# Modulated layers with attention, gated convolution, linear recurrence and squared-ReLU MLP

A Trainium2 kernel in raw Bass, and a series of changes to it. Each change is traced through the code, then its result is given.

The kernel takes 256 or 512 tokens, kept as eight chunks in `X`, through the stages L0, L1, M0, KV and M1, each step being a norm, a weight unit, an attention or a recurrence. The sync queue loads raw weights into four slots. The scalar engine copies them to `whi`, the vector engine writes the remainder to `wlo`, and the tensor engine multiplies into two alternating `PM` buffers. The scalar and vector engines evacuate the results, many of them through scratch `T`, four slots of 512 columns where the pool engine works too, and attention holds its tiles in `Ps`, `PTs` and `st8`. Order comes from named semaphores: `tick` and `link` number the increments, `at` looks a number up from a first build, and `C.last` is the newest increment of the block being traced.

## The inputs

The reference program's inputs, by name, type and shape:

~~~text
x: float32 [1, 256, 1024]
c: float32 [1, 1024]
ctx: float32 [1, 256, 1024]
c_ctx: float32 [1024]
w_ada: float32 [2, 1024, 6144]
b_ada: float32 [2, 6144]
norm1_g: float32 [2, 1024]
norm2_g: float32 [2, 1024]
w_in: float32 [2, 1024, 2048]
a_ws: float32 [2, 4, 128, 128]
a_bs: float32 [2, 4, 128]
b_qnorm: float32 [2, 64]
b_knorm: float32 [2, 64]
b_sink: float32 [2, 8]
c_qnorm: float32 [2, 32]
c_knorm: float32 [2, 32]
c_lam: float32 [2, 4, 32]
c_subln: float32 [2, 64]
w_out: float32 [2, 1024, 1024]
w_up: float32 [2, 1024, 5632]
conv_w: float32 [2, 3, 1, 5632]
conv_b: float32 [2, 5632]
w_down: float32 [2, 2816, 1024]
c_2: float32 [1, 1024]
ada_w_2: float32 [2, 1024, 6144]
ada_b_2: float32 [2, 6144]
norm1_g_2: float32 [2, 1024]
norm2_g_2: float32 [2, 1024]
mlp_w1_2: float32 [2, 1024, 4096]
mlp_w2_2: float32 [2, 4096, 1024]
lru_w_in_2: float32 [1, 1024, 2816]
lru_conv_w_2: float32 [1, 4, 1408]
lru_conv_b_2: float32 [1, 1408]
lru_gate_a_w_2: float32 [1, 16, 88, 88]
lru_gate_a_b_2: float32 [1, 1408]
lru_gate_x_w_2: float32 [1, 16, 88, 88]
lru_gate_x_b_2: float32 [1, 1408]
lru_lambda_2: float32 [1, 1408]
lru_w_out_2: float32 [1, 1408, 1024]
kv_norm_g_2: float32 [1024]
kv_ada_w_2: float32 [1024, 2048]
kv_ada_b_2: float32 [2048]
kv_w_2: float32 [1024, 2048]
k_norm_g_2: float32 [64]
attn_w_q_2: float32 [1, 1024, 1024]
q_norm_g_2: float32 [1, 64]
rel_bias_2: float32 [1, 16, 257]
attn_w_o_2: float32 [1, 1024, 1024]
~~~

## The kernel

This version passes the check below. Parts that the changes do not touch are left out, as marked.

~~~python
from contextlib import ExitStack
import math
import numpy as np
import concourse.bass as bass
from concourse import mybir
F32 = mybir.dt.float32
F32R = mybir.dt.float32r
ALU = mybir.AluOpType
ACT = mybir.ActivationFunctionType
AX = mybir.AxisListType.X
P = 128
D = 1024
KD = D // P
SEQ = 256
CTX = 256
FF = 2816
NFF = FF // P
HALF = NFF // 2
LW = 1408
NL = LW // P
LB = 88
FF2 = 4096
EPS = 1e-6
NEG = -1e30
UMAX = 2048
RAW, SPLIT = 4, 3
AUXN = 3
HEADS_B = [0, 4, 1, 5, 2, 6, 3, 7]
ROWS = {}
# ... lines 30 to 37 left out
NROW = _n
NVEC = 26
CTXV = 8
FEAT = {}
# ... lines 42 to 46 left out
NFEAT = _n
CONST = {"ident": 0, "ones": 128, "mask": 256, "cb": 512, "sb": 640, "cc": 768, "sc": 832}
NCONST = 896
# ... lines 50 to 56 left out
GATES = gate_tiles()
GATE_UNITS = [list(range(a, min(a + 2, NL))) for a in range(0, NL, 2)]
MODTYPE = ["shift", "scale", "gate", "shift", "scale", "gate"]
def vec_base(stage):
    return {"L0": 0, "L1": 6, "M0": 12, "KV": 18, "M1": 20}[stage]
def make_units():
    u = []
    def add(kind, st, idx, kt, cols, T, **more):
        u.append(dict(kind=kind, st=st, idx=idx, kt=kt, cols=cols, T=T, i=len(u), **more))
    for l in range(2):
        T = 512 if l == 0 else 256
# ... lines 68 to 85 left out
    def mlp(st):
        for h in range(2):
            for n in range(8):
                add("w1", st, h * 8 + n, KD, 256, 256)
            for n in range(KD):
                add("w2", st, h * KD + n, 16, 128, 256)
# ... lines 92 to 100 left out
UNITS = make_units()
NU = len(UNITS)
def first_of(kind, st):
    return next(u["i"] for u in UNITS if u["kind"] == kind and u["st"] == st)
# ... lines 105 to 139 left out
PROGRAM = make_program()
FEEDS = {("out", "L0"): 1, ("down", "L0"): 2, ("out", "L1"): 3, ("down", "L1"): 4, ("lout", "M0"): 5,
         ("w2", "M0"): 6, ("out", "M1"): 8}
FIRST_HALF = {"down": KD, "w2": KD}
def fed_norm(u):
    n = FEEDS.get((u["kind"], u["st"]))
    if n is None or u["idx"] < FIRST_HALF.get(u["kind"], 0):
        return None
    return n
def chunks_of(u):
    if u["kind"] == "out":
        return [2 * u["idx"], 2 * u["idx"] + 1]
    return [u["idx"] % KD]
# ... lines 153 to 170 left out
ADA_AT = ada_plan()
ADA_FIRST = list(range(8))
REDUCE_AT = [[a // 2 for a in (ADA_AT[i - 1] if i else []) if a % 2] for i in range(NU)]
# ... lines 174 to 180 left out
RAW_ORDER = raw_order()
RAW_AT = {key: n for n, key in enumerate(RAW_ORDER)}
# ... lines 183 to 202 left out
class Counts:
    def __init__(self, known, sems):
        self.known, self.sems, self.seen, self.n = known, sems, {}, {}
    def tick(self, name, key, by=1):
        self.n[name] = self.n.get(name, 0) + by
        assert (name, key) not in self.seen, (name, key)
        self.seen[name, key] = self.n[name]
        self.last = self.sems[name], self.n[name]
        return self.sems[name], by
    def link(self, name):
        self.n[name] = self.n.get(name, 0) + 1
        self.last = self.sems[name], self.n[name]
        return self.sems[name], 1
    def has(self, name, key):
        return (name, key) in self.known
    def at(self, name, key):
        if not self.known:
            return self.sems[name], 1
        return self.sems[name], self.known[name, key]
    def note(self, name, key, value):
        self.seen[name, key] = value
    def noted(self, name, key):
        return self.known.get((name, key), 0)
SEMAPHORES = ["small", "x_in", "hi", "lo", "raw_used", "unit", "pm_act", "pm_dve", "aux", "aux_act", "aux_dve",
              "silu_c", "adasum", "mod", "sq", "sumsq", "sd", "rinv", "xr", "hmod", "hhi", "hlo", "xres",
              "zsq", "zss", "zsd", "z", "ztr", "vcopy", "gel", "avn", "mixm", "othi", "otlo",
              "negm", "p", "pt_act", "pt_dve", "ptr", "pv", "snk", "snkx", "o", "ocs", "ocss", "ocsd", "ocn",
              "cv1", "cvd", "silu", "prod", "ghi", "glo", "lg", "lx", "lxd", "lr", "la", "lm", "ls", "lh", "cstdma", "rowsdma", "mixdma", "biasdma",
              "act_chain", "dve_chain", "pool_chain", "outd", "prep", "prepa"]
def build(nc, A, known):
    with ExitStack() as stack:
        sems = {n: stack.enter_context(nc.semaphore("s_" + n)) for n in SEMAPHORES}
        raw_in = [stack.enter_context(nc.semaphore(f"s_raw{n}")) for n in range(RAW)]
        C = Counts(known, sems)
        tick, at = C.tick, C.at
        cursor = [16512]
        def sb(name, cols, dt=F32, offset=None):
            if offset is None:
                offset = cursor[0]
                cursor[0] += -(-cols * 4 // 32) * 32
            return nc.alloc_sbuf_tensor_at(name, [P, cols], dt, offset=offset)
# ... lines 244 to 247 left out
        X = sb("X", KD * 512)
        Hhi = sb("Hhi", KD * 512, F32R)
        Hlo = sb("Hlo", KD * 512, F32R)
        T = sb("T", 4 * 512)
# ... lines 252 to 256 left out
        QT = sb("QT", 9 * 512, F32, reg0 + 8192)
# ... lines 258 to 261 left out
        GT = sb("GT", NL * 256, F32, reg0)
        XR = sb("XR", NL * 256, F32, reg0 + NL * 1024)
        LA = sb("LA", NL * 256, F32, reg0 + 2 * NL * 1024)
        LU = sb("LU", NL * 256, F32, reg0 + 3 * NL * 1024)
# ... lines 266 to 281 left out
        PM = stack.enter_context(nc.psum_tensor("PM", [P, 2, 1024], F32))
        PX = stack.enter_context(nc.psum_tensor("PX", [P, AUXN, 512], F32))
        PO = stack.enter_context(nc.psum_tensor("PO", [P, 512], F32))
        ident = cst[:, 0:128]
        ones = cst[:, 128:256]
        def fcol(name, n):
            return feat[:, FEAT[name] + n:FEAT[name] + n + 1]
        def row(name, l):
            a, w = ROWS[name, l]
            return rows[:, a:a + w]
        def modc(v, who, k):
            n = v * 16 + who * 8 + k
            return mod[:, n:n + 1]
        def slot_raw(n, size):
            return raw[:, (n % RAW) * UMAX:(n % RAW) * UMAX + size]
        def wslot(buf, i, size, off=0):
            a = (i % SPLIT) * UMAX + off
            return buf[:, a:a + size]
        def usize(u):
            return u["kt"] * u["cols"]
        def raw_ready(eng, key):
            n = RAW_AT[key]
            eng.wait_ge(raw_in[n % RAW], 16 * (n // RAW + 1))
        def pm(i, a, n):
            return PM[:, i % 2, a:a + n]
        def aux(key, a=0, n=512):
            b = C.noted("bank", key)
            return PX[:, b, a:a + n]
        def view(ap, pattern, **k):
            return ap.rearrange(pattern, **k)
        def bcast(ap, shape):
            return ap.to_broadcast(shape)
        def tslot(n, w=512):
            return T[:, n * 512:n * 512 + w]
        def heads(u):
            l = int(u["st"][1]) if u["st"][0] == "L" else 0
            return {"bq0": (64, 4, "bq", "b"), "bq1": (64, 4, "bq", "b"), "bkv": (64, 2, "bk", "b"), "cq": (32, 8, "cq", "c"),
                    "ck": (32, 8, "ck", "c"), "k": (64, 4, "k2", None), "q": (64, 4, "q2", None)}[u["kind"]] + (l,)
        def qk_halves(u):
            return {"bq0": [0, 1], "bq1": [2, 3], "bkv": [4], "cq": [5, 6], "ck": [7, 8]}.get(u["kind"]) or \
                [2 * u["idx"], 2 * u["idx"] + 1]
        def zbuf(u):
            n = u["i"] % 2
            if u["st"][0] == "L":
                return zu[:, n * 1024:n * 1024 + 256 * u["nt"]]
            return zu2[:, n * 512:n * 512 + 512]
        def is_qk(u):
            return u["kind"] in ("bq0", "bq1", "bkv", "cq", "ck", "k", "q")
        def rinv_of(n, W):
            return tslot(2) if W == 512 else X[:, 7 * 512 + 256:8 * 512]
        def moving(u):
            if u["kind"] in ("down", "w2"):
                return Ghi, Glo, u["T"]
            if u["st"] == "L1" and u["idx"] < 8 and u["kind"] not in ("out", "up", "down"):
                return Hhi, Hlo, 512
            return Hhi, Hlo, u["T"]
        def ptiles(st):
            base, w = (zu, 512) if st != "M1" else (zu2, 256)
            return ([base[:, n * w:(n + 1) * w] for n in range(2)], [base[:, (2 + n) * w:(3 + n) * w] for n in range(2)])
        def stat(what, g, a=0, n=8):
            o = what * 16 + (g % 2) * 8
            return st8[:, o + a:o + a + n]
        NEGM, DEN, SNK, REC = range(4)
        NTOK = {"L0": 4, "L1": 2, "M1": 2}
# ... lines 346 to 351 left out
        def _(sp):
            sp.dma_start(feat[:, :], A["feat"]).then_inc(*tick("small", "feat", 16))
            sp.dma_start(X[:, :], A["x0"]).then_inc(*tick("x_in", 0, 16))
            for n, (what, k) in enumerate(RAW_ORDER):
                if n >= RAW:
                    sp.wait_ge(*at("raw_used", n - RAW))
                if what == "ada":
                    src, size = A["ada"][k], UMAX
                else:
                    u = UNITS[k]
                    size = usize(u)
                    src = A[{"L": "wl", "M": "wm", "K": "wm"}[u["st"][0]] + f"_{size}"][A["place"][k]]
                sp.dma_start(slot_raw(n, size), src).then_inc(raw_in[n % RAW], 16)
            for c in range(KD):
                sp.wait_ge(*at("xres", ("M1", "last", c)))
                sp.dma_start(A["out"][:, c, :], X[:, c * 512:c * 512 + 256]).then_inc(*tick("outd", c, 16))
            sp.wait_ge(*at("outd", KD - 1))
        def pool_prod(pool, u):
            i, W = u["i"], u["T"]
            g, val = tslot(2 * (i % 2), W), tslot(2 * (i % 2) + 1, W)
            pool.wait_ge(*at("silu", i))
            pool.wait_ge(*at("cvd", (i, 1)))
            pool.tensor_tensor(g, g, val, ALU.mult).then_inc(*tick("prod", i))
        @block.gpsimd
        def _(pool):
            pool.dma_start(cst[:, :], A["cst"]).then_inc(*tick("cstdma", 0, 16))
            pool.dma_start(rows[:, :], bass.AP.partition_broadcast(A["rows"], P)).then_inc(*tick("rowsdma", 0, 16))
            def load_mix(l):
                pool.dma_start(wsT[:, :], A["wsT"][l]).then_inc(*tick("mixdma", ("wsT", l), 16))
                for hh in range(2):
                    src = A["abs"][l, hh]
                    pool.dma_start(bsb[64 * hh:64 * hh + 64, :], bass.AP.partition_broadcast(src, 64))\
                        .then_inc(*tick("mixdma", ("bs", l, hh), 16))
            load_mix(0)
            for step in PROGRAM:
                if step[0] == "norm":
                    _, n, st, W = step
                    v = vec_base(st) + (3 if n in (1, 3, 5, 8) else 0)
                    if step[1] == 2:
                        pool.wait_ge(*at("unit", first_of("bq0", "L1") - 1))
                        load_mix(1)
                    if n == 6:
                        pool.wait_ge(*at("unit", first_of("k", "KV") - 1))
                        src = A["bias"]
                        pool.dma_start(view(bias2[:, :], "p (h k) -> p h k", h=16), src).then_inc(*tick("biasdma", 0, 16))
                    pool.wait_ge(*at("mod", v + 1))
                    for k in range(KD):
                        pool.wait_ge(*at("xr", (n, k)))
                        for who in range(W // 256):
                            t = tslot(k % 2)[:, who * 256:who * 256 + 256]
                            ins = pool.tensor_scalar(t, t, modc(v + 1, who, k), modc(v, who, k), ALU.mult, ALU.add)
                        ins.then_inc(*tick("hmod", (n, k)))
                if step[0] == "unit":
                    u = UNITS[step[1]]
                    i = u["i"]
                    if u["kind"] == "up" and u["idx"] % HALF > 0:
                        pool_prod(pool, UNITS[i - 1])
                    if u["kind"] == "down" and u["idx"] % KD == 0:
                        pool_prod(pool, UNITS[i - 1])
        @block.scalar
        def _(act):
            def link(ins):
                ins.then_inc(*C.link("act_chain"))
                act.wait_ge(*C.last)
            def split_hi(i):
                if i >= NU:
                    return
                u = UNITS[i]
                raw_ready(act, ("w", i))
                if i >= SPLIT:
                    act.wait_ge(*at("unit", i - SPLIT))
                act.activation(wslot(whi, i, usize(u)), slot_raw(RAW_AT["w", i], usize(u)), ACT.Copy)\
                    .then_inc(*tick("hi", i))
            def squares(n, chunks, W):
                for k in chunks:
                    if n:
                        act.wait_ge(*at("xres", (n, k)))
                    else:
                        act.wait_ge(*at("x_in", 0))
                    if k >= 2:
                        act.wait_ge(*at("sumsq", (n, k - 2)))
                    act.activation(tslot(2 + k % 2, W), X[:, k * 512:k * 512 + W], ACT.Square).then_inc(*tick("sq", (n, k)))
            act.wait_ge(*at("small", "feat"))
            act.activation(silc[:, :], feat[:, FEAT["c"]:FEAT["c"] + 24], ACT.Silu).then_inc(*tick("silu_c", 0))
            act.wait_ge(*at("prep", "lam"))
            act.activation(view(lamt[:, :], "p (l c) -> p l c", l=2)[:, :, 2:4], view(lamt[:, :], "p (l c) -> p l c", l=2)[:, :, 0:2],
                           ACT.Exp).then_inc(*tick("prepa", "lam"))
            act.wait_ge(*at("prep", "lru"))
            act.activation(lk[:, 2 * NL:3 * NL], lk[:, NL:2 * NL], ACT.Exp, scale=-1.0).then_inc(*tick("prepa", "lru"))
            squares(0, range(KD), 512)
            def ffn_stage2(u):
                i, W = u["i"], u["T"]
                g = tslot(2 * (i % 2), W)
                act.wait_ge(*at("cvd", (i, 0)))
                act.activation(g, g, ACT.Silu).then_inc(*tick("silu", i))
            def ffn_stage3(u):
                i, W = u["i"], u["T"]
                k = u["idx"] % HALF
                act.wait_ge(*at("prod", i))
                act.activation(Ghi[:, k * W:(k + 1) * W], tslot(2 * (i % 2), W), ACT.Copy).then_inc(*tick("ghi", i))
            def evac(u):
                i, W, kind = u["i"], u["T"], u["kind"]
                act.wait_ge(*C.last)
                if is_qk(u):
                    d, g, _, _, _ = heads(u)
                    nt, w = u["nt"], (128 if kind == "bkv" else 256)
                    act.wait_ge(*at("unit", i))
                    src = view(pm(i, 0, nt * 256), "p (t c) -> p t c", t=nt)
                    dst = view(T[:, 0:nt * w], "p (t c) -> p t c", t=nt)
                    act.activation(dst, src[:, :, 0:w], ACT.Square).then_inc(*tick("zsq", i))
                    if kind == "bkv":
                        act.activation(view(vt[:, :], "p (t c) -> p t c", t=4)[:, 0:nt, 256:384], src[:, :, 128:256], ACT.Copy)\
                            .then_inc(*tick("vcopy", i))
                    act.wait_ge(*at("zss", i))
                    n = nt * g
                    act.activation(zst[:, 32:32 + n], zst[:, 0:n], ACT.Sqrt, scale=1.0 / d, bias=eps[:, :]).then_inc(*tick("zsd", i))
                elif kind == "cv":
                    nt = u["nt"]
                    act.wait_ge(*at("unit", i))
                    act.activation(view(vt[:, :], "p (t c) -> p t c", t=4)[:, 0:nt, 384:640],
                                   view(pm(i, 0, nt * 256), "p (t c) -> p t c", t=nt), ACT.Copy).then_inc(*tick("pm_act", i))
                elif kind == "v":
                    n = u["idx"] - 4
                    act.wait_ge(*at("unit", i))
                    act.activation(view(VT2[:, :], "p (t c) -> p t c", t=2)[:, :, n * 256:n * 256 + 256],
                                   view(pm(i, 0, 512), "p (t c) -> p t c", t=2), ACT.Copy).then_inc(*tick("pm_act", i))
                elif kind == "av":
                    nt = u["nt"]
# ... lines 480 to 524 left out
                    r, g = tslot(2 * (i % 2)), tslot(2 * (i % 2) + 1)
                    if u["idx"] % 8 >= 2:
                        act.wait_ge(*at("glo", i - 2))
                    act.activation(view(r, "p (c t) -> p c t", c=2), view(pm(i, 0, 1024), "p (c t) -> p c t", c=2)[:, :, 0:256],
                                   ACT.Relu).then_inc(*tick("pm_act", i))
                    act.wait_ge(*at("pm_act", i))
                    act.activation(g, r, ACT.Square).then_inc(*tick("silu", i))
                    act.wait_ge(*at("silu", i))
                    k = u["idx"] % 8
                    act.activation(Ghi[:, k * 512:k * 512 + 512], g, ACT.Copy).then_inc(*tick("ghi", i))
                n = fed_norm(u)
                if n is not None:
                    squares(n, chunks_of(u), 512 if u["st"] == "L0" or n == 2 else 256)
            def attn(st):
                tiles = attention_tiles(st)
                Ps, PTs = ptiles(st)
                nt = NTOK[st]
                if st != "M1":
                    for j in range(2):
                        for tp in range(nt // 2):
                            act.wait_ge(*at("mixm", (st, j, tp)))
                            W = 128 * nt
                            act.activation(Hhi[:, j * W + tp * 256:j * W + tp * 256 + 256], tslot((j * 2 + tp) % 2, 256), ACT.Copy)\
                                .then_inc(*tick("othi", (st, "a", j, tp)))
                for n in range(len(tiles) + 4):
                    act.wait_ge(*C.last)
                    if n < len(tiles):
                        x = tiles[n]
                        g = groups[st, x["grp"]]
                        act.wait_ge(*at("negm", (st, n)))
                        if n >= 2:
                            act.wait_ge(*at("aux", ("T", st, n - 2)))
                        dst = Ps[n % 2][:, 0:x["nk"]]
                        src = dst if st == "M1" else aux(("S", st, n), 0, x["nk"])
                        ins = act.activation(dst, src, ACT.Exp, bias=stat(NEGM, g, x["slot"], 1),
                                             accum_out=stat(DEN, g, x["slot"], 1))
                        ins.then_inc(*tick("p", (st, n)))
                        if x["slot"] == 7 and x["grp"][0] == "b":
                            act.wait_ge(*at("snk", (st, n)))
                            act.activation(stat(SNK, g), stat(SNK, g), ACT.Exp).then_inc(*tick("snkx", (st, n)))
                    if 1 <= n <= len(tiles) and (n - 1) % 2 == 0:
                        x = tiles[n - 1]
                        act.wait_ge(*at("aux", ("T", st, n - 1)))
                        if n - 1 >= 2:
                            act.wait_ge(*at("pv", (st, n - 3)))
                        act.activation(PTs[(n - 1) % 2][:, 0:x["nk"]], aux(("T", st, n - 1), 0, x["nk"]), ACT.Copy)\
                            .then_inc(*tick("aux_act", ("T", st, n - 1)))
                    if n >= 4 and tiles[n - 4]["slot"] == 7 and tiles[n - 4]["grp"][0] != "c":
                        x = tiles[n - 4]
                        key = ("OT", st, x["grp"])
                        act.wait_ge(*at("aux", key))
                        c0 = 2 if st != "M1" else 4 * x["grp"][2]
                        W = 128 * nt
                        dst = view(Hhi[:, c0 * W:(c0 + 4) * W], "p (c t) -> p c t", c=4)[:, :, x["t"] * 128:x["t"] * 128 + 128]
                        act.activation(dst, view(aux(key), "p (c t) -> p c t", c=4), ACT.Copy).then_inc(*tick("othi", key))
                if st != "M1":
# ... lines 581 to 586 left out
                    W = 128 * nt
# ... lines 588 to 592 left out
            def root(n, W):
                act.wait_ge(*at("sumsq", (n, 7)))
                act.activation(rinv_of(n, W), PO[:, 0:W], ACT.Sqrt, scale=1.0 / D, bias=eps[:, :]).then_inc(*tick("sd", n))
# ... lines 596 to 608 left out
                    prev = UNITS[first_of("out", step[1]) - 1]
                    attn(step[1])
                elif step[0] == "lsplit":
                    act.wait_ge(*at("unit", first_of("lgate", "M0") - 1))
                    for j in range(NL):
                        act.wait_ge(*at("lxd", j))
                        act.activation(Hhi[:, j * 256:j * 256 + 256], XR[:, j * 256:j * 256 + 256], ACT.Copy).then_inc(*tick("hhi", ("x", j)))
                elif step[0] == "lscan":
                    act.wait_ge(*at("lm", 0))
                    act.activation(XR[:, :], XR[:, :], ACT.Sqrt, scale=-1.0).then_inc(*tick("ls", 0))
                    for j in range(NL):
                        act.wait_ge(*at("lh", j))
                        act.activation(Hhi[:, j * 256:j * 256 + 256], LU[:, j * 256:j * 256 + 256], ACT.Copy).then_inc(*tick("hhi", ("y", j)))
                else:
                    u = UNITS[step[1]]
                    i = u["i"]
                    up_before = u["kind"] in ("up", "down") and UNITS[i - 1]["kind"] == "up"
                    if up_before:
                        ffn_stage2(UNITS[i - 1])
                    split_hi(i + 2)
                    if up_before:
                        ffn_stage3(UNITS[i - 1])
                    evac(u)
        @block.vector
        def _(dve):
            def link(ins):
                ins.then_inc(*C.link("dve_chain"))
                dve.wait_ge(*C.last)
            def split_lo(i):
                if i >= NU:
                    return
                u = UNITS[i]
                dve.wait_ge(*at("hi", i))
                n = RAW_AT["w", i]
                dve.tensor_tensor(wslot(wlo, i, usize(u)), slot_raw(n, usize(u)), wslot(whi, i, usize(u)).bitcast(F32), ALU.subtract)\
                    .then_inc(*tick("raw_used", n))
            def ada(a):
                hv, part = a // 2, a % 2
                v = hv // 2
                who_c = 0 if v < 12 else 2
                n = RAW_AT["ada", a]
                raw_ready(dve, ("ada", a))
                if part == 0 and hv >= 2:
                    dve.wait_ge(*at("aux", ("ada", hv - 2)))
                for k in range(4):
                    w = slot_raw(n, UMAX)[:, k * 512:k * 512 + 512]
                    kk = part * 4 + k
                    for who in range(2 if v < CTXV else 1):
                        s = silc[:, (who_c + who) * 8 + kk:(who_c + who) * 8 + kk + 1]
                        dst = acc[:, (hv % 2) * 1024 + who * 512:(hv % 2) * 1024 + who * 512 + 512]
                        if kk == 0:
                            ins = dve.tensor_scalar(dst, w, s, None, ALU.mult)
                        else:
                            ins = dve.scalar_tensor_tensor(out=dst, in0=w, scalar=s, in1=dst, op0=ALU.mult, op1=ALU.add)
                        last = k == 3 and who == (1 if v < CTXV else 0)
                        if last:
                            ins.then_inc(*tick("raw_used", n))
                        else:
                            ins.then_inc(*C.link("dve_chain"))
                    dve.wait_ge(*C.last)
            def ada_done(hv):
                v, half = hv // 2, hv % 2
                key = ("ada", hv)
                dve.wait_ge(*at("aux", key))
                nw = 2 if v < CTXV else 1
                base = {0: 0, 1: 6, 2: 12, 3: 18, 4: 20}[0 if v < 6 else 1 if v < 12 else 2 if v < 18 else 3 if v < 20 else 4]
                kind = MODTYPE[v - base]
                dst = view(mod[:, v * 16:v * 16 + 16], "p (w k) -> p w k", w=2)[:, 0:nw, half * 4:half * 4 + 4]
                srcv = view(aux(key, 0, 8), "p (w k) -> p w k", w=2)[:, 0:nw, :]
                bia = feat[:, FEAT["bada"] + v * 8 + half * 4:FEAT["bada"] + v * 8 + half * 4 + 4].unsqueeze(1).to_broadcast([P, nw, 4])
                ins = dve.tensor_tensor(dst, srcv, bia, ALU.add)
                if kind == "scale":
                    norm = {1: 0, 4: 1, 7: 2, 10: 3, 13: 4, 16: 5, 19: 6, 21: 7, 24: 8}[v]
                    ins.then_inc(*tick("aux_dve", key))
                    dve.wait_ge(*at("aux_dve", key))
                    g = feat[:, FEAT["norm"] + norm * 8 + half * 4:FEAT["norm"] + norm * 8 + half * 4 + 4].unsqueeze(1).to_broadcast([P, nw, 4])
                    ins = dve.scalar_tensor_tensor(out=dst, in0=dst, scalar=1.0, in1=g, op0=ALU.add, op1=ALU.mult)
                    ins.then_inc(*tick("mod", v if half else ("half", v)))
                else:
                    ins.then_inc(*tick("aux_dve", key))
            def mod_ready(v):
                return at("aux_dve", ("ada", 2 * v + 1))
            dve.memset(eps[:, :], EPS).then_inc(*tick("prep", "eps"))
            dve.wait_ge(*at("rowsdma", 0))
            dve.wait_ge(*at("cstdma", 0))
# ... lines 694 to 728 left out
            def head_norm(u):
# ... lines 730 to 756 left out
                for t in range(2):
# ... lines 758 to 760 left out
                    for h in range(2):
                        dve.tensor_tensor(ss[:, :, :, h, :], zz[:, :, :, 1 - h, :],
                                          sn[:, :, h, :].unsqueeze(1).to_broadcast([P, g, 2, f]), ALU.mult)\
                            .then_inc(*C.link("dve_chain"))
                dve.wait_ge(*C.last)
                for t in range(2):
                    zg = view(z[:, t * 256:t * 256 + w], "p (g d) -> p g d", d=d)
                    ins = dve.tensor_tensor(zg, zg, cst[:, ct + t * d:ct + (t + 1) * d].unsqueeze(1).to_broadcast([P, g, d]), ALU.mult)
                    ins.then_inc(*C.link("dve_chain"))
                dve.wait_ge(*C.last)
                zx = view(z[:, 0:512], "p (t c) -> p t c", t=2)[:, :, 0:w]
                dve.tensor_tensor(zx, zx, view(sw, "p (t c) -> p t c", t=2), ALU.add).then_inc(*tick("z", i))
# ... lines 773 to 782 left out
            def residual(u):
# ... lines 784 to 791 left out
                for m, c in enumerate(cs):
                    for who in range(W // 256):
# ... lines 794 to 799 left out
                        elif lastw and final:
                            ins.then_inc(*tick("xres", (st, "last", c)))
                        elif lastw and m == len(cs) - 1:
                            ins.then_inc(*tick("pm_dve", i))
                            dve.wait_ge(*at("pm_dve", i))
            def evac(u):
                i, W, kind = u["i"], u["T"], u["kind"]
                dve.wait_ge(*C.last)
                if is_qk(u):
                    head_norm(u)
                elif kind == "av":
                    nt = u["nt"]
                    dve.wait_ge(*at("zsq", i))
                    dve.reduce_sum(zst[:, 0:4 * nt], view(T[:, 0:nt * 256], "p (g d) -> p g d", d=64), AX).then_inc(*tick("zss", i))
                    dve.wait_ge(*at("zsd", i))
                    link(dve.reciprocal(zst[:, 64:64 + 4 * nt], zst[:, 32:32 + 4 * nt]))
                    v4 = view(view(vt[:, :], "p (t c) -> p t c", t=4)[:, 0:nt, 0:256], "p t (g d) -> p t g d", d=64)
                    r4 = view(zst[:, 64:64 + 4 * nt], "p (t g) -> p t g", t=nt).unsqueeze(3).to_broadcast([P, nt, 4, 64])
                    dve.tensor_tensor(v4, v4, r4, ALU.mult).then_inc(*tick("avn", i))
                elif kind in ("out", "down", "lout", "w2"):
                    residual(u)
                    return
                elif kind == "up":
                    l, j = int(u["st"][1]), u["idx"]
                    ns = W // 256
                    for part in range(2):
                        n = j + part * NFF
                        dve.wait_ge(*at("cv1", (i, part)))
                        ps = view(pm(i, part * 512, W), "p (s t) -> p s t", s=ns)
                        y = view(tslot(2 * (i % 2) + part, W), "p (s t) -> p s t", s=ns)
                        link(dve.scalar_tensor_tensor(out=y[:, :, 1:256], in0=ps[:, :, 0:255], scalar=fcol("cw", (l * 3 + 0) * 44 + n),
                                                      in1=y[:, :, 1:256], op0=ALU.mult, op1=ALU.add))
                        dve.scalar_tensor_tensor(out=y[:, :, 0:255], in0=ps[:, :, 1:256], scalar=fcol("cw", (l * 3 + 2) * 44 + n),
                                                 in1=y[:, :, 0:255], op0=ALU.mult, op1=ALU.add).then_inc(*tick("cvd", (i, part)))
                elif kind == "lin":
                    j = u["idx"]
                    dve.wait_ge(*at("lx", j))
                    for s in range(1, 4):
                        y = XR[:, j * 256 + s:j * 256 + 256]
                        ins = dve.scalar_tensor_tensor(out=y, in0=pm(i, 512, 256 - s), scalar=fcol("lcw", (3 - s) * NL + j), in1=y,
                                                       op0=ALU.mult, op1=ALU.add)
                        if s < 3:
                            link(ins)
                        else:
                            ins.then_inc(*tick("lxd", j))
                elif kind == "lgate":
                    for j in GATE_UNITS[u["idx"]]:
                        dve.wait_ge(*at("lr", j))
                        base = (j % 2) * 1024
                        ig, th, s = (T[:, base + a * 256:base + a * 256 + 256] for a in (1, 2, 3))
                        a_, u_, x_ = (b[:, j * 256:j * 256 + 256] for b in (LA, LU, XR))
                        link(dve.tensor_scalar(a_, th, 1.0, None, ALU.add))
                        link(dve.reciprocal(s, a_))
                        link(dve.scalar_tensor_tensor(out=s, in0=s, scalar=2.0, in1=th, op0=ALU.mult, op1=ALU.mult))
                        link(dve.tensor_scalar(a_, s, -1.0, 1.0, ALU.mult, ALU.add))
                        link(dve.tensor_tensor(u_, ig, x_, ALU.mult))
                        dve.scalar_tensor_tensor(out=x_, in0=s, scalar=2.0, in1=s, op0=ALU.subtract, op1=ALU.mult).then_inc(*tick("la", j))
                elif kind == "w1":
                    dve.wait_ge(*at("ghi", i))
                    k = u["idx"] % 8
                    dve.tensor_tensor(Glo[:, k * 512:k * 512 + 512], tslot(2 * (i % 2) + 1), Ghi[:, k * 512:k * 512 + 512].bitcast(F32),
                                      ALU.subtract).then_inc(*tick("glo", i))
            def ffn_lo(u):
                i, W = u["i"], u["T"]
                k = u["idx"] % HALF
                dve.wait_ge(*at("ghi", i))
                dve.tensor_tensor(Glo[:, k * W:(k + 1) * W], tslot(2 * (i % 2), W), Ghi[:, k * W:(k + 1) * W].bitcast(F32), ALU.subtract)\
                    .then_inc(*tick("glo", i))
            def attn(st):
                tiles = attention_tiles(st)
                Ps, PTs = ptiles(st)
                nt = NTOK[st]
                W = 128 * nt
                if st != "M1":
                    l = int(st[1])
                    dve.wait_ge(*at("mixdma", ("bs", l, 1)))
                    dve.wait_ge(*at("pm_act", first_of("au", st)))
                    for j in range(2):
                        for tp in range(nt // 2):
                            key = ("mix", st, j, tp)
                            dve.wait_ge(*C.last)
                            dve.wait_ge(*at("aux", key))
                            m = tslot((j * 2 + tp) % 2, 256)
                            for hh in range(2):
                                q = slice(64 * hh, 64 * hh + 64)
                                src = PX[q, C.noted("bank", key), :].rearrange("p (t g c) -> p t g c", t=2, g=2)[:, :, hh, :]
                                bs = bsb[q, j * 128:j * 128 + 128].unsqueeze(1).to_broadcast([64, 2, 128])
                                mm = m[q, :].rearrange("p (t c) -> p t c", t=2)
                                ins = dve.tensor_tensor(mm, src, bs, ALU.add)
                                if hh == 0:
                                    link(ins)
                                else:
                                    ins.then_inc(*tick("aux_dve", key))
                            dve.wait_ge(*at("aux_dve", key))
                            dve.tensor_tensor(m, m, ub[:, j * W + tp * 256:j * W + tp * 256 + 256], ALU.mult).then_inc(*tick("mixm", (st, j, tp)))
                            dve.wait_ge(*at("othi", (st, "a", j, tp)))
                            o = j * W + tp * 256
                            dve.tensor_tensor(Hlo[:, o:o + 256], m, Hhi[:, o:o + 256].bitcast(F32), ALU.subtract)\
                                .then_inc(*tick("otlo", (st, "a", j, tp)))
                for n in range(len(tiles) + 4):
                    dve.wait_ge(*C.last)
                    if n < len(tiles):
                        x = tiles[n]
                        g, s = groups[st, x["grp"]], x["slot"]
                        key = ("S", st, n)
                        dve.wait_ge(*at("aux", key))
# ... lines 906 to 994 left out
            for step in PROGRAM:
# ... lines 996 to 1013 left out
                elif step[0] == "attn":
                    last = UNITS[first_of("out", step[1]) - 1]
                    if is_qk(last):
                        qk_copy(last)
                    attn(step[1])
                elif step[0] == "lsplit":
# ... lines 1020 to 1055 left out
        def _(pe):
# ... lines 1057 to 1070 left out
            def pm_free(i):
                if i >= 2:
# ... lines 1073 to 1082 left out
                    if u["kind"] in ("out", "down", "lout", "w2"):
# ... lines 1084 to 1087 left out
                        elif u["st"] == "M1" and u["kind"] == "w2" and u["idx"] >= KD:
                            pe.wait_ge(*at("xres", ("M1", "last", c)))
            def three(out, st_hi, st_lo, mv_hi, mv_lo, first, last):
                pe.matmul(out, st_hi, mv_hi, start=first, stop=False)
                pe.matmul(out, st_hi, mv_lo, start=False, stop=False)
                return pe.matmul(out, st_lo, mv_hi, start=False, stop=last)
            def operand_ready(u, k):
                kind, st, idx = u["kind"], u["st"], u["idx"]
# ... lines 1096 to 1120 left out
            def unit(u):
                i, kt, kind = u["i"], u["kt"], u["kind"]
                pe.wait_ge(*at("raw_used", RAW_AT["w", i]))
                pm_free(i)
                mh, ml, S = moving(u)
# ... lines 1126 to 1142 left out
                else:
                    W = u["T"]
# ... lines 1145 to 1163 left out
            def ada_sum(hv):
                key = ("ada", hv)
                v = hv // 2
                dst = take(key)
                pe.wait_ge(*at("raw_used", RAW_AT["ada", 2 * hv + 1]))
                for who in range(2 if v < CTXV else 1):
                    for c in range(4):
# ... lines 1171 to 1183 left out
            def attn(st):
# ... lines 1185 to 1206 left out
                for n in range(len(tiles) + 4):
                    if n < len(tiles):
# ... lines 1209 to 1216 left out
                        if mask:
                            c = 128 * (1 - t)
                            ins = pe.matmul(dst[:, c:c + 128], ident, cst[:, CONST["mask"] + t * 128:CONST["mask"] + t * 128 + 128],
                                            start=False, stop=True)
                        ins.then_inc(*tick("aux", key))
                    if 1 <= n <= len(tiles):
# ... lines 1223 to 1269 left out
            for step in PROGRAM:
# ... lines 1271 to 1274 left out
                if step[0] == "attn":
                    last = UNITS[first_of("out", step[1]) - 1]
                    if is_qk(last):
                        transposes(last)
                    attn(step[1])
                if step[0] == "unit":
# ... lines 1281 to 1291 left out
                    if n is not None:
                        late = [(n, k, 512 if u["st"] == "L0" or n == 2 else 256) for k in chunks_of(u)]
        return C.seen
def _units_of(w, kt, order=None):
    K, N = w.shape
# ... lines 1297 to 1303 left out
def _lay_out(I):
# ... lines 1305 to 1307 left out
    store = {}
    place = [None] * NU
    hb = np.concatenate([ar(h * 64, h * 64 + 64) for h in HEADS_B])
    def put(i, a):
        u = UNITS[i]
        name = {"L": "wl", "M": "wm", "K": "wm"}[u["st"][0]] + f"_{a.shape[1]}"
        place[i] = len(store.setdefault(name, []))
        store[name].append(a)
    pos = 0
# ... lines 1317 to 1339 left out
    def mlp(l):
        out = []
        for h in range(2):
            out += _units_of(f["mlp_w1_2"][l], KD, [ar(h * 2048 + a, h * 2048 + a + 256) for a in range(0, 2048, 256)])
            out += _units_of(f["mlp_w2_2"][l][h * 2048:(h + 1) * 2048], 16, group(D, 128))
        return out
# ... lines 1346 to 1371 left out
    abs_ = f["a_bs"].reshape(2, 2, 2, P).transpose(0, 2, 1, 3).reshape(2, 2, 256)
    q, k = ar(128)[:, None] + 128, ar(256)[None, :]
    bias = f["rel_bias_2"][0][:, np.clip(q - k, -128, 128) + 128].transpose(1, 0, 2)
    out = {n: np.stack(v) for n, v in store.items()}
    out.update(ada=np.stack(ada), feat=feat, rows=rows, x0=x0, wsT=wsT, abs=abs_, bias=bias, cst=_constants())
    return {n: np.ascontiguousarray(v, np.float32) for n, v in out.items()}, place
def _constants():
    c = np.zeros((P, NCONST), np.float32)
    c[:, 0:128] = np.eye(P)
    c[:, 128:256] = 1.0
    p, j = np.arange(P)[:, None], np.arange(P)[None, :]
    c[:, 256:384] = np.where(j <= p, 0.0, NEG)
    c[:, 384:512] = np.where(j >= p, 0.0, NEG)
    tok = np.arange(SEQ)
    pos = np.stack([tok // 64, tok % 64], 1).astype(np.float32)
    for d, a, b in ((64, CONST["cb"], CONST["sb"]), (32, CONST["cc"], CONST["sc"])):
        f = d // 4
        inv = np.float32(10000.0) ** (-np.arange(f, dtype=np.float32) / np.float32(f))
        ang = (pos[:, :, None] * inv.astype(np.float32)).astype(np.float32)
        cos, sin = np.cos(ang), np.sin(ang)
        cs = np.stack([cos, cos], 2).reshape(2, P, d).transpose(1, 0, 2).reshape(P, 2 * d)
        sn = np.stack([-sin, sin], 2).reshape(2, P, d).transpose(1, 0, 2).reshape(P, 2 * d)
        c[:, a:a + 2 * d] = cs
        c[:, b:b + 2 * d] = sn
    return c
def write_program(nc, arrays, place, known):
    A = {n: nc.dram_tensor(f"in_{n}", a.shape, F32, kind="ExternalInput").ap() for n, a in arrays.items()}
    A["out"] = nc.dram_tensor("out_x", (P, KD, SEQ), F32, kind="ExternalOutput").ap()
    A["place"] = place
    return build(nc, A, known)
def kernel(**inputs):
    import concourse.bacc as bacc
    from concourse.bass_utils import run_bass_kernel_spmd
    arrays, place = _lay_out(inputs)
    counts = {}
    for _ in range(2):
        nc = bacc.Bacc("TRN2", target_bir_lowering=False, num_devices=1)
        counts = write_program(nc, arrays, place, counts)
    r = run_bass_kernel_spmd(nc, [{f"in_{n}": a for n, a in arrays.items()}], core_ids=[0])
    got = r.results[0]["out_x"]
    return np.ascontiguousarray(got.transpose(2, 1, 0).reshape(1, SEQ, D))
~~~

## The check

Each version is built for the chip and then run in the instruction-level simulator with its race detector on. The run must end, and the outputs must be finite and agree with the reference within bounds. A version can fail by a data race (a PSUM bank conflict among them), a semaphore race, a deadlock, NaN or inf, wrong values, a read of memory that it has not written, or a refusal by the build. The simulator fills memory that was never written with NaN and refuses most reads of bytes that still belong to an earlier tile.

## Change 1, to the kernel above

This one passes the check and is taken as given; a later change starts from it.

~~~diff
--- before.py
+++ after.py
@@ -451,7 +451,6 @@
                 act.activation(Ghi[:, k * W:(k + 1) * W], tslot(2 * (i % 2), W), ACT.Copy).then_inc(*tick("ghi", i))
             def evac(u):
                 i, W, kind = u["i"], u["T"], u["kind"]
-                act.wait_ge(*C.last)
                 if is_qk(u):
                     d, g, _, _, _ = heads(u)
                     nt, w = u["nt"], (128 if kind == "bkv" else 256)
@@ -547,7 +546,6 @@
                             act.activation(Hhi[:, j * W + tp * 256:j * W + tp * 256 + 256], tslot((j * 2 + tp) % 2, 256), ACT.Copy)\
                                 .then_inc(*tick("othi", (st, "a", j, tp)))
                 for n in range(len(tiles) + 4):
-                    act.wait_ge(*C.last)
                     if n < len(tiles):
                         x = tiles[n]
                         g = groups[st, x["grp"]]
@@ -1394,19 +1392,19 @@
         c[:, a:a + 2 * d] = cs
         c[:, b:b + 2 * d] = sn
     return c
-def write_program(nc, arrays, place, known):
+def _new_program(arrays, place, known):
+    import concourse.bacc as bacc
+    nc = bacc.Bacc("TRN2", target_bir_lowering=False, num_devices=1)
     A = {n: nc.dram_tensor(f"in_{n}", a.shape, F32, kind="ExternalInput").ap() for n, a in arrays.items()}
     A["out"] = nc.dram_tensor("out_x", (P, KD, SEQ), F32, kind="ExternalOutput").ap()
     A["place"] = place
-    return build(nc, A, known)
+    seen = build(nc, A, known)
+    return nc, seen
 def kernel(**inputs):
-    import concourse.bacc as bacc
     from concourse.bass_utils import run_bass_kernel_spmd
     arrays, place = _lay_out(inputs)
-    counts = {}
-    for _ in range(2):
-        nc = bacc.Bacc("TRN2", target_bir_lowering=False, num_devices=1)
-        counts = write_program(nc, arrays, place, counts)
+    _, counts = _new_program(arrays, place, {})
+    nc, _ = _new_program(arrays, place, counts)
     r = run_bass_kernel_spmd(nc, [{f"in_{n}": a for n, a in arrays.items()}], core_ids=[0])
     got = r.results[0]["out_x"]
     return np.ascontiguousarray(got.transpose(2, 1, 0).reshape(1, SEQ, D))
~~~

## Change 2, on top of change 1

~~~diff
--- before.py
+++ after.py
@@ -451,6 +451,7 @@
                 act.activation(Ghi[:, k * W:(k + 1) * W], tslot(2 * (i % 2), W), ACT.Copy).then_inc(*tick("ghi", i))
             def evac(u):
                 i, W, kind = u["i"], u["T"], u["kind"]
+                act.wait_ge(*C.last)
                 if is_qk(u):
                     d, g, _, _, _ = heads(u)
                     nt, w = u["nt"], (128 if kind == "bkv" else 256)
@@ -546,6 +547,7 @@
                             act.activation(Hhi[:, j * W + tp * 256:j * W + tp * 256 + 256], tslot((j * 2 + tp) % 2, 256), ACT.Copy)\
                                 .then_inc(*tick("othi", (st, "a", j, tp)))
                 for n in range(len(tiles) + 4):
+                    act.wait_ge(*C.last)
                     if n < len(tiles):
                         x = tiles[n]
                         g = groups[st, x["grp"]]
@@ -875,7 +877,6 @@
                     for j in range(2):
                         for tp in range(nt // 2):
                             key = ("mix", st, j, tp)
-                            dve.wait_ge(*C.last)
                             dve.wait_ge(*at("aux", key))
                             m = tslot((j * 2 + tp) % 2, 256)
                             for hh in range(2):
~~~

The change puts `act.wait_ge(*C.last)` back in the scalar `evac` and `attn` loop, and removes `dve.wait_ge(*C.last)` from the vector `attn` mix loop. Two things are to be checked: whether the first write to `m` is ordered after all earlier accesses to those bytes of `T`, and whether each later write to `m` is ordered after the `Hlo` subtraction that read the same slot.

The first `m` of a layer is columns 0 to 255 of `T`. Scalar `evac` leaves the squares of query and key units there, and it waits for `zss`, the tick of the vector sum over them, before its `Sqrt` ticks `zsd`. The order does not break at this write.

In L0 `NTOK` is 4, `tp` takes 0 and 1, and the slots run 0, 1, 0, 1, with a whole pass and its `link` between two uses of one slot. In L1 `NTOK` is 2, `tp` is only 0, and `(j * 2 + tp) % 2` is 0 for both values of `j`.

So with `j` 0 the subtraction reads slot 0 and ticks `otlo`. With `j` 1 the queue waits only on `aux` of the new `key`, and the add writes slot 0. The newest vector instruction known complete is the multiply, through `mixm` and `othi`. The Trainium skill's page "VectorE: DVE Perf Modes" calls the drain a start-to-start gap and no fence, so the write races that read.

Verdict: it fails with a data race.

Result: the version failed with a data race.

~~~text
RaceCondition: Single-core race (core 0)
WRITE(T_56) without proper synchronization with prior op READ(T_56) which is DVE instruction #987, but this WRITE is only synchronized with DVE instructions through #986.
Prior Instruction I-5906 : DVE TensorTensor wait:S[s_othi]>=11 out=[dt.float32r@Hlo_55_set:[[4096, 128], [1, 256]]] in=[dt.float32@T_56_set:[[2048, 128], [1, 256]], dt.float32@Hhi_54_set:[[4096, 128], [1, 256]]] op=AluOpType.subtract  update:S[s_otlo]++1
Current Instruction I-5908 : DVE TensorTensor wait:S[s_aux]>=182 out=[dt.float32@T_56_set:[[2048, 64], [1, 256]]] in=[dt.float32@PX_set+512:[[1536, 64], [256, 2], [1, 128]], dt.float32@bsb_64_set+128:[[256, 64], [0, 2], [1, 128]]] op=AluOpType.add  update:S[s_dve_chain]++1
~~~

## Change 3, to the kernel above

~~~diff
--- before.py
+++ after.py
@@ -547,7 +547,6 @@
                             act.activation(Hhi[:, j * W + tp * 256:j * W + tp * 256 + 256], tslot((j * 2 + tp) % 2, 256), ACT.Copy)\
                                 .then_inc(*tick("othi", (st, "a", j, tp)))
                 for n in range(len(tiles) + 4):
-                    act.wait_ge(*C.last)
                     if n < len(tiles):
                         x = tiles[n]
                         g = groups[st, x["grp"]]
~~~

The change removes the `act.wait_ge(*C.last)` that opened each pass of the tile loop in the scalar `attn`. Two things are to be checked: whether the waits on `negm`, `aux` and `pv` order each write to `Ps` and `PTs` after every earlier access to the same buffer, and whether the `DEN` and `SNK` columns of `st8` are written only after their previous accesses have completed.

At the removed line `C.last` is the scalar block's own newest increment, so the line ordered scalar instructions only behind scalar instructions. Tile `n` goes to `Ps[n % 2]`, where the scalar queue last wrote for tile `n - 2`. In M1 the `Exp` works in place on scores already in that buffer, and the wait on `negm` before it stays. `act.wait_ge(*at("aux", ("T", st, n - 2)))` stays, and T is the transpose made from that tile's finished `Exp`. The scalar copy runs only for even `n - 1`, so it always writes `PTs[0]`. Its previous write was for tile `n - 3`, and the wait on `pv` of `n - 3` covers the product that consumed it. Both buffers keep their order.

A `DEN` column is `16 + (g % 2) * 8` plus the slot. Slot 7 closes a group and the group parity picks the set, so a column returns two groups later. By pass `n` the queue has waited for every T up to `n - 2`, hence for those `Exp` writes. `SNK` lies at columns 32 to 47, apart from `DEN`. Its in-place `Exp` directly follows the wait on `snk` of the same tile, and no wait between the scalar and vector queues around either set is touched.

Verdict: it passes the check.

Result: the version passed the check.

## Change 4, on top of change 3

~~~diff
--- before.py
+++ after.py
@@ -630,9 +630,11 @@
                     evac(u)
         @block.vector
         def _(dve):
+            chain = [0]
             def link(ins):
-                ins.then_inc(*C.link("dve_chain"))
-                dve.wait_ge(*C.last)
+                chain[0] += 1
+                ins.then_inc(sems["dve_chain"], 1)
+                dve.wait_ge(sems["dve_chain"], chain[0])
             def split_lo(i):
                 if i >= NU:
                     return
@@ -663,8 +665,12 @@
                         if last:
                             ins.then_inc(*tick("raw_used", n))
                         else:
-                            ins.then_inc(*C.link("dve_chain"))
-                    dve.wait_ge(*C.last)
+                            chain[0] += 1
+                            ins.then_inc(sems["dve_chain"], 1)
+                    if last:
+                        dve.wait_ge(*at("raw_used", n))
+                    else:
+                        dve.wait_ge(sems["dve_chain"], chain[0])
             def ada_done(hv):
                 v, half = hv // 2, hv % 2
                 key = ("ada", hv)
@@ -876,7 +882,6 @@
                     for j in range(2):
                         for tp in range(nt // 2):
                             key = ("mix", st, j, tp)
-                            dve.wait_ge(*C.last)
                             dve.wait_ge(*at("aux", key))
                             m = tslot((j * 2 + tp) % 2, 256)
                             for hh in range(2):
~~~

The change counts `dve_chain` in a local list within `link` and `ada`, names `raw_used` outright in the wait that ends `ada`, and removes `dve.wait_ge(*C.last)` from the vector `attn` mix loop. Two things are to be checked: whether every wait on `dve_chain`, in `head_norm` too, names a count reached only when the instructions it guards have completed, and whether writes to `m` follow all earlier accesses to its bytes.

At the end of `ada` the flag `last` is true, so it waits on the `raw_used` tick of its final instruction. Its other instructions, and `link`, count `dve_chain` in `chain`. For `v < CTXV` one call has eight instructions and seven such increments. Norm 0 waits for `mod` 1, so pieces 0 to 7 of `ADA_FIRST` bring 56 increments before the first `head_norm`.

`head_norm` still calls `C.link("dve_chain")`, a counter that none of those 56 advances. Its swap products, two `t` by two `h`, raise that counter by four, and `dve.wait_ge(*C.last)` names a number at least 56 below the increments issued. The number is reached before any of the four products completes. The next multiply writes `zg` in place, in the `zu` bytes that the first product reads through `zz`, and this is a race.

The mix loop holds a second fault: in L1 both `j` use slot 0 of `T`, and no wait covers the earlier subtraction. L0's `head_norm` runs long before it.

Verdict: it fails with a data race.

Result: the version failed with a data race.

~~~text
RaceCondition: Single-core race (core 0)
WRITE(zu_59) without proper synchronization with prior op READ(zu_59) which is DVE instruction #137, but this WRITE is only synchronized with DVE instructions through #136.
Prior Instruction I-3943 : DVE TensorTensor wait:S[s_dve_chain]>=97 out=[dt.float32@T_56_set+1024:[[2048, 128], [32, 8], [1, 16]]] in=[dt.float32@zu_59_set+16:[[2048, 128], [32, 8], [1, 16]], dt.float32@cst_76_set+640:[[896, 128], [0, 4], [32, 2], [1, 16]]] op=AluOpType.mult  update:S[s_dve_chain]++1
Current Instruction I-3948 : DVE TensorTensor wait:S[s_dve_chain]>=4 out=[dt.float32@zu_59_set:[[2048, 128], [1, 256]]] in=[dt.float32@zu_59_set:[[2048, 128], [1, 256]], dt.float32@cst_76_set+512:[[896, 128], [0, 4], [1, 64]]] op=AluOpType.mult  update:S[s_dve_chain]++1
  F
~~~
